# A change to a kernel

A Trainium2 kernel in raw Bass. Each change is traced through the code before it is run; then its result is given, and at the end why.

## The inputs

From the reference program:

~~~python
D_MODEL = 1024
BATCH = 1
SEQ = 256
DEPTH = 1
HEAD_DIM = 64
N_HEADS_A = D_MODEL // (2 * HEAD_DIM)
N_HEADS_B = D_MODEL // (2 * HEAD_DIM)
WIDTH_A = N_HEADS_A * HEAD_DIM
WIDTH_B = N_HEADS_B * HEAD_DIM
MIX_WIDTH = WIDTH_A + WIDTH_B
N_IDX_HEADS = 8
IDX_DIM = 64
TOPK_MAX = 256
D_FF = 2816
N_BUCKETS = 32
MAX_DISTANCE = 128
SPARSE_BLOCK = 32
SB_BLOCK = 128
N_SUBLAYERS = 3
N_MOD = 3 * N_SUBLAYERS
EPS = 1e-6
IN_SIZES = [WIDTH_A, WIDTH_A, WIDTH_A, N_IDX_HEADS * IDX_DIM, IDX_DIM, N_IDX_HEADS,
            WIDTH_B, WIDTH_B, WIDTH_B]
IN_COLS = sum(IN_SIZES)
IN_SPLITS = list(np.cumsum(IN_SIZES)[:-1])
FOURIER_GROUPS = 4
FOURIER_WIDTH = D_MODEL // 2
FOURIER_GROUP_DIM = FOURIER_WIDTH // FOURIER_GROUPS
MLA_HEADS = 8
QK_NOPE_DIM = 64
QK_ROPE_DIM = 32
V_HEAD_DIM = (D_MODEL // 2) // MLA_HEADS
Q_LORA_RANK = 384
KV_LORA_RANK = 256
Q_BLOCK = 128
ROPE_THETA = 10000.0
NORM_EPS = 1e-6
N_ADA = 9
SPLIT_1 = FOURIER_WIDTH
SPLIT_2 = SPLIT_1 + Q_LORA_RANK
def setup_inputs(seed=0):
    out = dict(first_inputs(seed))
    for name, value in second_inputs(seed + 1).items():
        if name != "x":
            out[name + "_2"] = value
    return out
def setup_inputs(seed=0):
    import zlib
    import numpy as np
    out = dict(_drawn_inputs(seed))
    spreads = {}
    factors = {'g_out_a': 5.218,
     'g_out_b': 5.179,
     'ada_b_2': 4.914,
     'ffn1_norm_2': 8.0,
     'mix_norm_2': 8.0,
     'q_norm_2': 8.0,
     'w_q_up_2': 8.0,
     'kv_norm_2': 8.0,
     'w_kv_up_2': 3.713,
     'w_mla_out_2': 3.765,
     'ffn2_norm_2': 55.033,
     'final_norm_2': 8.753}
    for name, (base, spread) in spreads.items():
        noise = np.random.default_rng([zlib.crc32(name.encode()), seed]).standard_normal(out[name].shape)
        drawn = base * np.exp(spread * noise) if base else spread * noise
        out[name] = __import__('jax').numpy.asarray(drawn.astype(out[name].dtype))
    for name, factor in factors.items():
        out[name] = (out[name] * factor).astype(out[name].dtype)
    return out
~~~

## The kernel

This version passes the check below. Parts that the changes do not touch are left out, as marked.

~~~python
import itertools
from contextlib import ExitStack
import concourse.bass as bass
from concourse import mybir
F32 = mybir.dt.float32
F32R = mybir.dt.float32r
I32 = mybir.dt.int32
ALU = mybir.AluOpType
ACT = mybir.ActivationFunctionType
AX = mybir.AxisListType
P = 128
D = 1024
S = 256
T = S // P
KD = D // P
F = 2816
FC = 256
NC = F // FC
# ... lines 19 to 24 stand in the diff
DH = 64
Q = 32
CAUSAL = 384
TOPK = 64
BUCKETS = 32
EPS = 1e-6
# ... lines 31 to 42 left out
def program(nc, a, out):
    ctx = ExitStack()
    with ctx:
        def sb(name, shape, dt=F32):
# ... lines 47 to 53 stand in the diff
        assert nc.sbuf_base == nT_at + 4 * KD * S
        nT_both = sb("nT_both", [P, KD, 2, S], F32R)
        nT_hi, nT_lo = nT_both[:, :, 0, :], nT_both[:, :, 1, :]
        w_raw = sb("w_raw", [P, 3, PIECE])
        w_hi = sb("w_hi", [P, 3, PIECE], F32R)
        w_lo = sb("w_lo", [P, 3, PIECE], F32R)
        sil = sb("sil", [P, 2, S])
        h_act = sb("h_act", [P, 2, S])
        hT_hi = sb("hT_hi", [P, 2, S], F32R)
        hT_lo = sb("hT_lo", [P, 2, S], F32R)
        gate = sb("gate", [P, 2, D])
# ... lines 65 to 74 left out
        ident = sb("ident", [P, P])
# ... lines 76 to 79 left out
        mod_col = sb("mod_col", [P, 6, 2, KD])
        c_in = sb("c_in", [P, 2, KD])
        c_act = sb("c_act", [P, 2, KD])
        stat = sb("stat", [P, 64])
        minus_half = sb("minus_half", [P, 4])
# ... lines 85 to 90 left out
        ps = ctx.enter_context(nc.psum_tensor("ps", [P, 8, NB], F32))
# ... lines 92 to 138 left out
        bias = nT
# ... lines 140 to 153 left out
        raw_loaded = [sem(f"raw_loaded{s}") for s in range(4)]
        hi_ready = [sem(f"hi_ready{s}") for s in range(4)]
        lo_ready = [sem(f"lo_ready{s}") for s in range(4)]
        w_used = [sem(f"w_used{s}") for s in range(4)]
# ... lines 158 to 161 left out
        pool_step = sem("pool_step")
# ... lines 163 to 171 left out
        first_sum, first_mods, first_hi, first_lo = map(
# ... lines 173 to 184 left out
        sq_done = sem("sq_done")
        ki_sq = sem("ki_sq")
        rms_done = sem("rms_done")
        y_ready = sem("y_ready")
        gated_first = sem("gated_first")
        n_tr = sem("n_tr")
        n_ready = sem("n_ready")
        n_act = sem("n_act")
        h_half = sem("h_half")
        n_hi = sem("n_hi")
        n_lo = sem("n_lo")
        h_done = sem("h_done")
# ... lines 197 to 203 left out
        fsq_done = sem("fsq_done")
# ... lines 205 to 239 left out
        STAGES = ["F0", "M1", "F1", "F2", "M2", "F3"]
# ... lines 241 to 248 left out
        NORM = {"F0": 0, "M1": 1, "F1": 2, "F2": 3, "M2": 4, "F3": 5, "end": 6}
# ... lines 250 to 266 left out
        gates = {
# ... lines 268 to 270 left out
            "F3": [(0, b2[8 * D:9 * D], 0, None, 0.5)],
        }
        n_gates = {"F0": 0, "F1": 2, "F2": 4, "F3": 5}
        n_vecs = {"F0": 4, "F1": 7, "F2": 8, "F3": 9}
        gate_uses = {"F0": (0, 1), "M1": (1, 1), "F1": (0, 2), "F2": (0, 3), "M2": (1, 2), "F3": (0, 4)}
        def fold_bank(group):
            if group in FOLDS[:4]:
                return (0, 1, 4, 5)[FOLDS.index(group)]
            return 7 if group.endswith("late") else 3
        def gate_bank(group):
            return 6 if group.endswith("late") else 2
# ... lines 282 to 287 stand in the diff
        gain_at = {1: (0, 80), 2: (0, 88), 3: (1, 72), 4: (1, 80), 5: (1, 88)}
        w_in = a["w_in"][0].rearrange("(k p) n -> p k n", p=P)
        w_in2 = a["w_in_2"][0].rearrange("(k p) n -> p k n", p=P)
# ... lines 291 to 299 left out
        AFTER = {"F0": "M1", "M1": "F1", "F1": "F2", "F2": "M2", "M2": "F3", "F3": "end"}
        POST = {"F0": 0, "M1": 1, "F1": 2}
        RMS = [f"F0 {t}" for t in range(T)]
        for stage, after in AFTER.items():
            if stage == "M1":
                RMS += ["index keys", "M1 out b", "M1 out a"]
            if stage == "M2":
                RMS += ["q latent", "kv latent"]
# ... lines 308 to 314 stand in the diff
        TRB = {"F0": 0, "M1": 8, "O1": 16, "F1": 20, "F2": 28, "M2": 36, "O2": 44, "F3": 48}
        def pairs_of(f):
            return HALF_PAIRS if f == "F0" else ALL_PAIRS
        def on_act(f):
            if f == "F0":
                return [(1, pair, i) for pair in range(PAIRS) for i in range(2)]
            return [] if f in ("O1", "O2") else ON_ACT
# ... lines 322 to 325 left out
        def pair_count(f, t, pair):
            return TRB[f] + pairs_of(f).index((t, pair)) + 1
# ... lines 328 to 331 left out
        def cols_ready(e, f, t, pair):
            by_act = [j for j, at in enumerate(on_act(f)) if at[:2] == (t, pair)]
            by_dve = [j for j, at in enumerate(on_dve(f)) if at[:2] == (t, pair)]
            if by_act:
                e.wait_ge(n_act, acts_to(f) + by_act[-1] + 1)
            if by_dve:
                e.wait_ge(n_ready, n_base(f) + by_dve[-1] + 1)
        def h_parts(f):
            return (NC + 1) * FFN.index(f)
        def squares(f, t):
            return 1 + t if f == "F0" else T + 4 * (NORM[f] - 1) + 2 * t + 2
        def raw(s, n=PIECE):
            return e_raw[:, 0:n] if s == SLOT_E else w_raw[:, s, 0:n]
        def hi(s, n=PIECE):
            return e_hi[:, 0:n] if s == SLOT_E else w_hi[:, s, 0:n]
        def lo(s, n=PIECE):
            return e_lo[:, 0:n] if s == SLOT_E else w_lo[:, s, 0:n]
        def norm_bank(f, t, pair):
            if f == "F0":
                return 4 + t + 2 * (pair // 2)
            if f in ("F1", "F3"):
# ... lines 353 to 362 stand in the diff
        def gate_up(f, half, c):
            first = isinstance(c, int) and c == 0
            if half:
# ... lines 366 to 402 left out
        def used(e, piece):
            e.wait_ge(w_used[piece[0]], piece[1] + 1)
# ... lines 405 to 414 left out
        def rms_ready(e, name):
            e.wait_ge(rms_done, RMS.index(name) + 1)
# ... lines 417 to 419 left out
        def probs_ready(e, h):
            if h in PT_DVE:
                e.wait_ge(pT_dve, PT_DVE.index(h) + 1)
            else:
                e.wait_ge(pT_out, [g for g in range(H) if g not in PT_DVE].index(h) + 1)
        def output_ready(e, stage, t, n):
            if t == 0 or (stage[0] == "F" and n == 0):
                e.wait_ge(out_bank, OUT0[stage] + 2 * t + n + 1)
            else:
                used(e, last_out[stage][n])
        block = ctx.enter_context(nc.Block())
        @block.sync
        def _(sp):
# ... lines 433 to 438 left out
            def load(s, use, parts):
                raw_free(s, use)
                for dst, src in parts:
                    sp.dma_start(dst, src).then_inc(raw_loaded[s], 16)
# ... lines 443 to 447 left out
            def load_gu(f, half, c):
# ... lines 449 to 452 left out
                for g, w in enumerate((wg, wu)):
                    src = w.rearrange("(k p) n -> p k n", p=P)[:, 4 * half:4 * half + 4, bass.ds(c * FC, FC)]
                    sp.dma_start(dst[:, :, g, :], src).then_inc(raw_loaded[s], 16)
# ... lines 456 to 524 left out
            def load_opener(half):
                s, _ = gate_up("F0", half, 0)
                dst = raw(s).rearrange("p (k g n) -> p k g n", g=2, n=FC)
                for part in range(2):
                    k = slice(2 * part, 2 * part + 2)
                    for g, w in enumerate(ffn_w["F0"][:2]):
                        cols = w.rearrange("(k p) n -> p k n", p=P)[:, 4 * half:4 * half + 4, 0:FC]
                        sp.dma_start(dst[:, k, g, :], cols[:, k]).then_inc(raw_loaded[s] if part else part_loaded, 16)
            for j in range(4):
                load_first(0, j)
            for t in range(T):
                sp.dma_start(x_res[:, t, :], a["x"][0, t * P:(t + 1) * P, :]).then_inc(x_loaded, 16)
# ... lines 537 to 540 left out
            for j in range(KD):
                if j in ON_DVE[0]:
                    sp.wait_ge(first_sum, j + 1)
                else:
                    sp.wait_ge(fold_mm, FOLDS.index("rows 0") + 1)
                load_first(1, j)
            sp.wait_ge(first_hi, 1)
# ... lines 548 to 579 left out
            for i in range(1, len(GROUPS1)):
                for half in (1, 0):
                    group1(i, half)
                if i == KI + 1:
                    sp.wait_ge(n_lo, TRB["M1"] + 2 * PAIRS)
                    pitch, rows = H * CAUSAL, P // H
                    for p0 in range(0, P, rows):
                        skew = bass.AP(toe_dram.tensor, toe_dram.offset + P - 1 - p0, [[pitch - 1, rows], [CAUSAL, H], [1, S]])
                        sp.dma_start(bias[p0:p0 + rows, :, :], skew).then_inc(bias_loaded, 16)
# ... lines 589 to 597 left out
            sp.wait_ge(h_done, 2 * NORM["M2"])
# ... lines 599 to 607 left out
            ffn_loads("F3", nothing, nothing)
            sp.wait_ge(lo_ready[SLOT_E], E0["F3"] + 1)
            sp.dma_start(last_gain, a["final_norm_2"].rearrange("(a n) -> a n", a=1).broadcast_to([P, D]))\
                .then_inc(x_loaded, 16)
            for t in range(T):
                sp.wait_ge(y_ready, 24 + 2 * t + 1)
                sp.dma_start(out[0, t * P:(t + 1) * P, :], y_row[:, t, :]).then_inc(out_stored, 16)
            sp.wait_ge(out_stored, 16 * T)
        @block.gpsimd
# ... lines 617 to 623 stand in the diff
                               pattern=[[-1, P]], channel_multiplier=1).then_inc(const_ready, 1)
            def rms(name, dst, ss, s, v, more=None):
                pool.wait_ge(s, v)
                if more is None:
# ... lines 628 to 637 stand in the diff
                for t in range(T):
                    if stage in POST:
                        rms(f"post {stage} {t}", stat[:, 10 + t:11 + t], stat[:, 56 + 2 * t:57 + 2 * t], fsq_done,
                            4 * POST[stage] + 2 * t + 2, stat[:, 57 + 2 * t:58 + 2 * t])
                    norm_rms(AFTER[stage], t)
            def spread_gate(f, i):
                n = n_gates[f] + i
                pool.wait_ge(gate_small, n + 1)
                pool.dma_start(gate_dram[n].rearrange("(r q) -> r q", q=Q), gate_row[:, i, :]).then_inc(gate_stored, 16)
# ... lines 647 to 653 stand in the diff
            boundary("F0")
            rms("index keys", stat[:, 14:16], stat[:, 12:14], ki_sq, 1)
            spread_gate("F0", 1)
# ... lines 657 to 687 left out
            pool.wait_ge(sq_done, squares("end", 1) - 1)
            pool.tensor_scalar(stat[:, 1:2], stat[:, 1:2], EPS, None, ALU.add).then_inc(pool_step, 1)
            pool.wait_ge(sq_done, squares("end", 1))
            pool.tensor_tensor(stat[:, 9:10], stat[:, 5:6], minus_half[:, 0:1], ALU.pow).then_inc(rms_done, 1)
            made.append("end 1")
            assert made == RMS
        @block.scalar
        def _(act):
            copy = lambda o, i: act.activation(o, i, ACT.Copy)
            def split_hi(s, use, n=PIECE):
                act.wait_ge(raw_loaded[s], use * 32 + 32)
                wait(act, w_used[s], use)
                copy(hi(s, n), raw(s, n)).then_inc(hi_ready[s], 1)
            def norm_square(f, t):
                if f == "F0":
# ... lines 703 to 708 stand in the diff
                    act.activation(y_row[:, t, cols], x_res[:, t, cols], ACT.Square, scale=D ** -0.5,
                                   accum_out=stat[:, 2 * n + t:2 * n + t + 1]).then_inc(sq_done, 1)
# ... lines 711 to 716 stand in the diff
                        for i in mine:
                            k = 2 * j + i
                            act.activation(nT[:, k, cols], norm_at(f, t, j, i), ACT.Identity,
                                           scale=mod_col[:, NORM[f], 0, k:k + 1], bias=mod_col[:, NORM[f], 1, k:k + 1]).then_inc(n_act, 1)
                    cols_ready(act, f, t, j)
# ... lines 722 to 731 stand in the diff
            def boundary(stage, then=lambda: None):
                f = AFTER[stage]
                if stage in POST:
                    output_squares(stage, 0)
                norm_square(f, 0)
                if stage in POST:
                    output_squares(stage, 1)
                if f == "end":
                    act.wait_ge(gained, 1)
                    rms_ready(act, "end 0")
                    act.activation(y_row[:, 0, :], gained_x(0, 0, D), ACT.Copy, scale=stat[:, 8:9]).then_inc(y_ready, 1)
                    act.wait_ge(h_half, 2 * NORM[f])
                    act.activation(y_row[:, 1, 0:NB], x_res[:, 1, 0:NB], ACT.Square, scale=D ** -0.5,
                                   accum_out=stat[:, 1:2]).then_inc(sq_done, 1)
                    act.wait_ge(gained, 2)
                    rms_ready(act, "end 1")
                    act.activation(y_row[:, 1, 0:NB], gained_x(1, 0, NB), ACT.Copy, scale=stat[:, 9:10]).then_inc(y_ready, 1)
# ... lines 749 to 754 left out
            def body(f, c, extra=None):
                i = FFN.index(f) * NC
                split_hi(*down_piece(f, c - 1))
                if isinstance(c, int) and c == 1:
                    act.wait_ge(row_tr, FFN.index(f) + 1)
                    copy(hT_hi[:].rearrange("p j n -> p (j n)"), ps[:, turned_bank(f), :]).then_inc(ht_hi, 1)
                else:
                    act.wait_ge(h_ready, c + i)
                    copy(hT_hi[:], h_act[:]).then_inc(ht_hi, 1)
# ... lines 764 to 766 left out
                if wide(f, c):
                    act.wait_ge(gate_mm, wide_at(f, c))
                    act.wait_ge(h_ready, c + i)
                    copy(sil[:], ps[:, 0:2, S:2 * S]).then_inc(g_rest, 1)
# ... lines 771 to 774 left out
                    copy(h_act[:], ps[:, 2:4, S:2 * S]).then_inc(u_rest, 1)
# ... lines 776 to 782 left out
            def row_silu_out(f):
                i = FFN.index(f)
                act.wait_ge(row_mm, STAGES.index(f) + 1)
# ... lines 786 to 788 left out
            def ffn(f, next_e=None, next_b=None, n=PIECE):
                row_silu_out(f)
                if f != "F0":
                    split_hi(*gate_up(f, 1, 1))
                body(f, 1)
                if f == "F0":
                    used(act, down_piece(f, 0))
# ... lines 796 to 806 stand in the diff
                act.wait_ge(c_loaded, 16 * i + 16)
                act.activation(c_act[:, i], c_in[:, i], ACT.Silu).then_inc(c_ready, 1)
            load_c(0)
# ... lines 810 to 824 left out
            copy(toe_rows, ps[:, 0, 0:CAUSAL]).then_inc(toe_sb, 1)
# ... lines 826 to 828 left out
            for t in range(T):
                rms_ready(act, f"F0 {t}")
                act.activation(y_row[:, t, :], x_res[:, t, :], ACT.Copy, scale=stat[:, 8 + t:9 + t]).then_inc(y_ready, 2)
            def opener_hi(half, c):
                s, use = gate_up("F0", half, c)
                act.wait_ge(raw_loaded[s] if c else part_loaded, 32 if c else 32 * half + 32)
                copy(hi(s)[:, 0:D], raw(s)[:, 0:D]).then_inc(first_hi, 1)
                act.wait_ge(raw_loaded[s], use * 32 + 32)
                copy(hi(s)[:, D:PIECE], raw(s)[:, D:PIECE]).then_inc(hi_ready[s], 1)
# ... lines 838 to 850 left out
            def row_group(g, i):
                used(act, piece1(0 if g else 1, g))
                for t in range(T):
                    copy(v_row[:, i, t, :], ps[:, 2 * (g % 2) + t, :]).then_inc(grp_out, 1)
            def out_square(half, i, t, s):
                act.wait_ge(s, t + 1)
                wait(act, osq_done, 2 * i + t - 1)
                act.activation(x_junk(t), y_row[:, t, half * NB:(half + 1) * NB], ACT.Square, scale=NB ** -0.5,
                               accum_out=stat[:, 4 + 2 * i + t:5 + 2 * i + t]).then_inc(osq_done, 1)
# ... lines 860 to 878 left out
            for h in range(H):
                act.wait_ge(z_mm, h + 1)
                act.activation(e_sb[:, h, :], ps[:, 4 + h % 4, 0:CAUSAL], ACT.Abs, scale=DH ** -0.5).then_inc(z_abs, 1)
            split_hi(*piece1(0, 5))
            act.wait_ge(z_abs, H)
            act.activation(e_sb[:], e_sb[:], ACT.Exp, scale=-1.0).then_inc(z_ln, 1)
            act.wait_ge(z_ln, 1)
            for half in range(2):
                heads = slice(HALF * half, HALF * half + HALF)
                act.activation(e_sb[:, heads], e_sb[:, heads], ACT.Ln, bias=1.0).then_inc(z_ln, 1)
# ... lines 889 to 895 left out
            for h in range(H):
                if h == 4:
                    split_hi(*out1[1, 1])
                for t in range(T):
                    act.wait_ge(lmax_ready, h + 1)
                    cols = slice(0, S) if t else slice(S, CAUSAL)
                    act.activation(u_sb[:, h, cols], u_sb[:, h, cols], ACT.Exp,
                                   bias=stat[:, 16 + 2 * h + t:17 + 2 * h + t],
                                   accum_out=trig[:, 0, t, h:h + 1]).then_inc(p_exp, 1)
# ... lines 905 to 944 left out
            def lat_squares(at, n, junk, first):
                act.wait_ge(grp_out, 14 + (4 if first else 6))
                for t in range(T):
                    wait(act, lat_sq, t if first else T + t)
                    act.activation(x_junk(junk)[:, 0:n], lat[:, t, at:at + n], ACT.Square, scale=n ** -0.5,
                                   accum_out=stat[:, 4 + 2 * junk + t:5 + 2 * junk + t]).then_inc(lat_sq, 1)
# ... lines 951 to 963 left out
            act.activation(trig[:, 2], trig[:, 0], ACT.Sin, scale=0.5).then_inc(trig_done, 1)
            def cu_evict(j):
                act.wait_ge(cu_mm, j + 1)
                copy(cu[:, 2 * j:2 * j + 2, :], ps[:, j, :].rearrange("p (g n) -> p g n", n=S)).then_inc(cu_out, 1)
            act.wait_ge(lat_out, 2)
            copy(hT_hi[:], h_act[:]).then_inc(lat_hi, 1)
            cu_evict(0)
            act.wait_ge(lat_out, 5)
            copy(xq_hi, nT[:, 0:3, :]).then_inc(lat_hi, 1)
# ... lines 973 to 977 left out
            for t in range(T):
                for n in range(2):
                    copy(kv_row[:, t, n * NB:(n + 1) * NB], ps[:, 4 + 2 * t + n, :]).then_inc(up_out, 1)
# ... lines 981 to 987 left out
            copy(fr_hi, nT[:, 4:8, :]).then_inc(f_hi, 1)
# ... lines 989 to 998 left out
            for h in range(H):
# ... lines 1000 to 1002 left out
                for t in range(T):
                    act.activation(prob4[:, h % 4, t * S:(t + 1) * S], ps[:, 4 + h % 3, t * S:(t + 1) * S], ACT.Exp,
                                   bias=stat[:, 16 + 2 * h + t:17 + 2 * h + t],
                                   accum_out=trig[:, 0, t, h:h + 1]).then_inc(s_exp, 1)
# ... lines 1007 to 1010 left out
            copy(om_hi, heads_T).then_inc(om_split_hi, 1)
            hi2("mla 1")
            hi2("out 0 0")
            def y_hi(j):
                act.wait_ge(n_ready, n_base("O2") + 2 * j + 2)
                copy(nT_hi[:, 2 * j:2 * j + 2, :], nT[:, 2 * j:2 * j + 2, :]).then_inc(n_hi, 1)
# ... lines 1017 to 1030 left out
        def _(dve):
# ... lines 1032 to 1036 left out
            def split_lo(s, use, n=PIECE):
                dve.wait_ge(hi_ready[s], use + 1)
                dve.tensor_tensor(lo(s, n), raw(s, n), hi(s, n).bitcast(F32), ALU.subtract).then_inc(lo_ready[s], 1)
            def lo_begin(s, use, n):
                dve.wait_ge(hi_ready[s], use + 1)
                dve.tensor_tensor(lo(s, n), raw(s, n), hi(s, n).bitcast(F32), ALU.subtract)
            def lo_rest(s, n):
                dve.tensor_tensor(lo(s)[:, n:PIECE], raw(s)[:, n:PIECE], hi(s)[:, n:PIECE].bitcast(F32), ALU.subtract)\
                    .then_inc(lo_ready[s], 1)
            def norm_row(f, t):
                rms_ready(dve, f"{f} {t}")
                for cols in ((slice(0, 2 * P), slice(2 * P, D)) if t == 0 else (slice(0, NB), slice(NB, D))):
# ... lines 1049 to 1055 stand in the diff
                    k = 2 * pair + i
                    dve.tensor_scalar(nT[:, k, t * P:(t + 1) * P], norm_at(f, t, pair, i),
                                      cols[:, 0, k:k + 1], cols[:, 1, k:k + 1], ALU.mult, ALU.add).then_inc(n_ready, 1)
# ... lines 1059 to 1064 stand in the diff
                                         apply_transpose=True)
            def fold_all(group):
                f = group.split()[0]
# ... lines 1068 to 1074 left out
            def mods_out(f):
                dve.wait_ge(fold_mm, FOLDS.index(f) + 1)
# ... lines 1077 to 1087 left out
            def gate_out(group, i):
# ... lines 1089 to 1091 left out
                dve.wait_ge(fold_mm, FOLDS.index(group) + 1)
# ... lines 1093 to 1116 left out
            def body(f, c, mods=False, hook=None, extra=None):
# ... lines 1118 to 1124 left out
                dve.tensor_tensor(hT_lo[:], h, hT_hi[:].bitcast(F32), ALU.subtract).then_inc(ht_lo, 1)
# ... lines 1126 to 1135 left out
                if wide(f, c):
                    dve.wait_ge(g_rest, wide_at(f, c))
                    dve.tensor_tensor(sil[:], ps[:, 0:2, 0:S], sil[:], ALU.add).then_inc(g_sum, 1)
                    dve.wait_ge(u_rest, wide_at(f, c))
                    dve.tensor_tensor(h_act[:], ps[:, 2:4, 0:S], h_act[:], ALU.add).then_inc(u_sum, 1)
# ... lines 1141 to 1160 left out
            def ffn(f, next_e=None):
# ... lines 1162 to 1173 left out
                body(f, NC - 2, hook=lambda: fold_all(f))
                body(f, NC - 1, hook=lambda: outs(f), extra=next_e)
                for j in range(2):
# ... lines 1177 to 1183 stand in the diff
                if n == 0 and t == 0:
                    dve.wait_ge(gate_loaded[gate_uses[stage][0]], 16 * gate_uses[stage][1])
                cols = slice(n * NB, (n + 1) * NB)
                return dve.tensor_tensor(y_row[:, t, cols], ps[:, output_at(stage, t) + n, :], gate[:, gate_uses[stage][0], cols], ALU.mult)
            def updated(stage, t, n):
                v = slice(n * NB, (n + 1) * NB)
                if stage in POST:
                    ins = dve.scalar_tensor_tensor(x_res[:, t, v], y_row[:, t, v], stat[:, 10 + t:11 + t], x_res[:, t, v],
                                                   ALU.mult, ALU.add)
                else:
                    ins = dve.tensor_tensor(x_res[:, t, v], x_res[:, t, v], y_row[:, t, v], ALU.add)
                ins.then_inc(h_done if n else h_half, 1)
# ... lines 1196 to 1206 left out
            def second_residual(stage, between):
                dve.wait_ge(gated_first, STAGES.index(stage) + 1)
                if stage in POST:
# ... lines 1210 to 1215 left out
                updated(stage, 1, 0)
                link(gated(stage, 1, 1))
                between()
# ... lines 1219 to 1230 stand in the diff
                    dve.wait_ge(h_done, 2 * NORM[f] - 1)
                    dve.tensor_tensor(gained_x(0, 0, D), x_res[:, 0, :], last_gain, ALU.mult).then_inc(gained, 1)
                    n0, n1 = slice(0, NB), slice(NB, D)
                    link(gated(stage, 1, 0))
                    updated(stage, 1, 0)
                    dve.wait_ge(h_half, 2 * NORM[f])
                    dve.tensor_tensor(gained_x(1, 0, NB), x_res[:, 1, n0], last_gain[:, n0], ALU.mult).then_inc(gained, 1)
# ... lines 1238 to 1244 stand in the diff
                    dve.scalar_tensor_tensor(y_row[:, 1, n1], x_res[:, 1, n1], stat[:, 9:10], last_gain[:, n1],
                                             ALU.mult, ALU.mult).then_inc(y_ready, 1)
                    return
# ... lines 1248 to 1266 left out
            def first_rows(half, js):
                for j in js:
# ... lines 1269 to 1273 left out
                    dve.wait_ge(first_sum, len(ON_DVE[0]) * half + ON_DVE[half].index(j))
                    dve.scalar_tensor_tensor(first_sums, row, c, first_sums, ALU.mult, ALU.add).then_inc(first_sum, 1)
# ... lines 1276 to 1279 left out
            def first_folded(half):
                k = slice(4 * half, 4 * half + 4)
                group = f"first {half}"
                dve.wait_ge(fold_mm, FOLDS.index(group) + 1)
# ... lines 1284 to 1289 left out
            def first_out(half):
# ... lines 1291 to 1293 left out
                dve.scalar_tensor_tensor(mod_col[:, 0, 0, k], mod_col[:, 0, 0, k], 1.0,
                                         vec_col[:, 0, 72 + 4 * half:76 + 4 * half], ALU.add, ALU.mult).then_inc(first_mods, 1)
            def opener_lo(half, c):
                s, use = gate_up("F0", half, c)
                dve.wait_ge(first_hi, OPENERS.index((half, c)) + 1)
                dve.tensor_tensor(lo(s)[:, 0:D], raw(s)[:, 0:D], hi(s)[:, 0:D].bitcast(F32), ALU.subtract).then_inc(first_lo, 1)
                dve.wait_ge(hi_ready[s], use + 1)
# ... lines 1301 to 1572 left out
            dve.tensor_tensor(fr_lo, nT[:, 4:8, :], fr_hi.bitcast(F32), ALU.subtract).then_inc(f_lo, 1)
# ... lines 1574 to 1601 left out
            def gate_ya(n):
                s, use = piece2(f"fourier {n}")
                dve.wait_ge(w_used[s], use + 1)
# ... lines 1605 to 1607 left out
            def gate_yb(n):
                s, use = piece2(f"mla {n}")
                dve.wait_ge(w_used[s], use + 1)
# ... lines 1611 to 1614 left out
                dve.tensor_tensor(v, v, sig[:, :, n * NB:(n + 1) * NB], ALU.add).then_inc(yb_out, 1)
# ... lines 1616 to 1619 left out
            dve.tensor_tensor(om_lo, heads_T, om_hi.bitcast(F32), ALU.subtract).then_inc(om_split_lo, 1)
# ... lines 1621 to 1624 left out
            def y_out(j):
                dve.wait_ge(n_tr, TRB["O2"] + j + 1)
                for i in range(2):
                    dve.tensor_copy(nT[:, 2 * j + i, :], ps[:, 6 + j % 2, i * S:(i + 1) * S]).then_inc(n_ready, 1)
            def y_lo(j):
                dve.wait_ge(n_hi, TRB["O2"] + j + 1)
                k = slice(2 * j, 2 * j + 2)
                dve.tensor_tensor(nT_lo[:, k, :], nT[:, k, :], nT_hi[:, k, :].bitcast(F32), ALU.subtract).then_inc(n_lo, 1)
# ... lines 1633 to 1649 left out
        def _(pe):
# ... lines 1651 to 1656 left out
            def norm_transposes(f, t, pairs=range(PAIRS)):
                for pair in pairs:
                    if f != "F0" and t == 0:
                        if pair < 2:
                            pe.wait_ge(y_ready, 4 * NORM[f] + pair + 1)
                    elif pair % 2 == 0:
                        pe.wait_ge(y_ready, 4 * NORM[f] + 2 * t + pair // 2 + 1)
# ... lines 1664 to 1673 stand in the diff
            def row_group(s, out_banks, n, first_norm=None, k_at=None, nk=4, x=None, start=None, stop=None, tiles=range(T), ks=None):
                for k in ks or range(nk):
                    kk = k_at + k
                    norm_waits(first_norm, tiles, kk)
                    for t in tiles:
                        xh, xl = x or (nT_hi, nT_lo)
                        last = mm3(out_banks[t], xh[:, kk, t * P:(t + 1) * P], xl[:, kk, t * P:(t + 1) * P],
                                   hi(s)[:, k * n:(k + 1) * n], lo(s)[:, k * n:(k + 1) * n],
                                   start=(k == 0 and bool(start)), stop=(k == nk - 1 and bool(stop)))
                return last
# ... lines 1684 to 1700 left out
            def gate_up_half(f, half, c, mid=None, each=None):
                s, use = gate_up(f, half, c)
                weights(s, use)
                if not wide(f, c):
                    col_group(s, half, 2 if isinstance(c, int) and c == 1 else 0, mid=mid, mid_at=2, each=each).then_inc(w_used[s], 1)
# ... lines 1706 to 1719 left out
                last.then_inc(w_used[s], 1)
# ... lines 1721 to 1724 left out
            def body(f, c, mid=None, first=None):
# ... lines 1726 to 1728 left out
                elif wide(f, c):
                    pe.wait_ge(row_silu, 2 * FFN.index(f) + 2)
# ... lines 1731 to 1739 left out
            def downs(f, c):
                i = FFN.index(f) * NC
# ... lines 1742 to 1744 left out
                begin = isinstance(c, int) and c == 1
                for t in range(T):
                    for j in range(2):
# ... lines 1748 to 1759 stand in the diff
                    for j in range(2):
                        for n in range(2):
                            last = down_tile(s0, hT_hi, hT_lo, t, j, n, False, False)
                    weights(s1, use1)
                    for n in range(2):
                        for j in range(2):
                            if n == 0:
# ... lines 1767 to 1777 stand in the diff
                    if n == 0:
                        last.then_inc(out_bank, 1)
            def first_tile(f, s, o, n, half, pairs):
                for pair in pairs:
                    blocks = [(2 * pair + i, slice((2 * pair + i - 4 * half) * n, (2 * pair + i - 4 * half + 1) * n)) for i in range(2)]
                    pe.wait_ge(n_hi, pair_count(f, 0, pair))
                    for kk, cols in blocks:
                        pe.matmul(o, nT_hi[:, kk, 0:P], hi(s)[:, cols], start=(kk == 0), stop=False, skip_group_check=True)
                        pe.matmul(o, nT_hi[:, kk, 0:P], lo(s)[:, cols], start=False, stop=False, skip_group_check=True)
                    pe.wait_ge(n_lo, pair_count(f, 0, pair))
                    for kk, cols in blocks:
                        last = pe.matmul(o, nT_lo[:, kk, 0:P], hi(s)[:, cols], start=False, stop=(kk == KD - 1), skip_group_check=True)
# ... lines 1790 to 1796 stand in the diff
                        o = [ps[:, b, 0:n] for b in banks]
                        if t:
                            row_group(s, o, n, f, 4 * half, start=(half == 0), stop=(half == 1), tiles=(t,)).then_inc(w_used[s], 1)
                            continue
                        if half:
                            first_tile(f, s, o[0], n, 1, [2])
                            norm_transposes(f, 1)
# ... lines 1804 to 1806 left out
            def row_transposes(f):
                pe.wait_ge(h_ready, NC * FFN.index(f) + 1)
# ... lines 1809 to 1834 left out
            def opening():
                def rows_of(half):
# ... lines 1837 to 1844 left out
                    pe.wait_ge(first_hi, 2 * half + 1)
                    pe.wait_ge(n_hi, pair_count("F0", 0, pairs[0]))
                    products(0, 0, nT_hi, hi)
                    pe.wait_ge(hi_ready[s], use + 1)
                    pe.wait_ge(n_hi, pair_count("F0", 0, pairs[1]))
                    products(0, 1, nT_hi, hi)
                    for part in range(2):
                        pe.wait_ge(n_lo, pair_count("F0", 0, pairs[part]))
# ... lines 1853 to 1855 left out
                    for part in range(2):
                        pe.wait_ge(n_hi, pair_count("F0", 1, pairs[part]))
# ... lines 1858 to 1864 left out
                    for part in range(2):
                        pe.wait_ge(n_lo, pair_count("F0", 1, pairs[part]))
                        last = products(1, part, nT_lo, hi)
                    last.then_inc(w_used[s], 1)
                def cols_of(half, mid=None, each=None):
# ... lines 1870 to 1875 left out
                    col_group(s, half, 2, mid=between, mid_at=2, each=each).then_inc(w_used[s], 1)
# ... lines 1877 to 1890 left out
            def ffn(f):
# ... lines 1892 to 1894 left out
                    first_rows(f, [gate_up(f, half, 0) for half in range(2)], NB, [row_bank(f, t) for t in range(T)])
                    body(f, 1, mid=lambda: row_transposes(f))
                with pe.Fori(2, NC - 2) as c:
# ... lines 1898 to 1904 stand in the diff
            pe.wait_ge(const_ready, 2)
            pe.wait_ge(rel_ready, 1)
# ... lines 1907 to 1910 left out
            for b in range(2):
                last = pe.transpose(ps[:, 7, b * P:b * P + VECS[b]], vec_rows[0:VECS[b], b, :], ident[0:VECS[b], 0:VECS[b]])
# ... lines 1913 to 1929 left out
            def group_half(g, half, mid=None):
                s, use = piece1(half, g)
                weights(s, use)
                col_group(s, half, 2 * (g % 2), None, 1 if g >= KI else 0, mid).then_inc(w_used[s], 1)
            def value_half(g, half):
                s, use = piece1(half, g)
                weights(s, use)
                row_group(s, [ps[:, 2 * (g % 2) + t, :] for t in range(T)], NB, None, 4 * half,
                          start=(half == 1), stop=(half == 0)).then_inc(w_used[s], 1)
# ... lines 1939 to 1945 left out
            last.then_inc(w_used[ki_piece[0]], 1)
# ... lines 1947 to 2056 left out
            banks = [[ps[:, output_at("M1", t) + n, :] for t in range(T)] for n in range(2)]
# ... lines 2058 to 2169 left out
            def gate_rows(k):
# ... lines 2171 to 2173 left out
                if k == 3:
                    last.then_inc(w_used[s], 1)
            def linear2(name, banks, x, ks=range(4)):
# ... lines 2177 to 2179 left out
                if 3 in ks:
                    last.then_inc(w_used[s], 1)
# ... lines 2182 to 2209 left out
            def y_transposes(half):
                pe.wait_ge(yb_out, half + 1)
                for j in range(2):
# ... lines 2213 to 2219 left out
                    last.then_inc(n_tr, 1)
            y_transposes(0)
            linear2("mla 1", (4, 5), (om_hi, om_lo), (2, 3))
            banks = [[ps[:, output_at("M2", t) + n, :] for t in range(T)] for n in range(2)]
            pe.wait_ge(ya_out, 2)
            pe.wait_ge(n_lo, TRB["O2"] + 2)
            for n in range(2):
                s, use = piece2(f"out 0 {n}")
                weights(s, use)
                row_group(s, banks[n], NB, None, 0, start=True).then_inc(w_used[s], 1)
                if n == 0:
                    y_transposes(1)
            pe.wait_ge(n_lo, TRB["O2"] + 4)
            for t in range(T):
# ... lines 2234 to 2239 stand in the diff
    import math
    import numpy as np
# ... lines 2242 to 2276 left out
~~~

## The check

Each version is built for the chip and then run in the instruction-level simulator with its race detector on. The run must end, and the outputs must be finite and agree with the reference within bounds. A version can fail by a data race, a semaphore race, a deadlock, NaN or inf, wrong values, a read of memory that it has not written, or a refusal by the build. The simulator fills memory that was never written with NaN and refuses most reads of bytes that still belong to an earlier tile.

## Change 1, to the kernel above

~~~diff
--- before.py
+++ after.py
@@ -19,6 +19,7 @@
 NB = 512
 PIECE = 2048
 LO_CUT = 1408
+HI_CUT = 512
 OUT_CUT = 704
 H = 8
 HALF = H // 2
@@ -47,7 +48,8 @@
             return ctx.enter_context(nc.sbuf_tensor(name, shape, dt))
         def sem(name):
             return ctx.enter_context(nc.semaphore(name))
-        x_res = sb("x_res", [P, T, D])
+        x_and_eps = sb("x_and_eps", [P, T, D + 8])
+        x_res = x_and_eps[:, :, 8:D + 8]
         y_row = sb("y_row", [P, T, D])
         nT_at = -(-nc.sbuf_base // 32) * 32
         nT = sb("nT", [P, KD, S])
@@ -282,6 +284,8 @@
         n_ada = {"F0": 0, "F1": 8, "F2": 16, "F3": 24}
         ON_DVE = [[0, 1, 2, 3, 4, 5, 6], [0, 1, 3, 4, 5, 6]]
         ON_PE = [[7], [2, 7]]
+        TURNED_EARLY = ["M2", "F3"]
+        NEXT_B = ["F0", "F1", "F2"]
         OPENERS = [(half, c) for half in range(2) for c in range(2)]
         def folded_to(group):
             return len([g for g in FOLDS[:FOLDS.index(group) + 1] if not g.startswith("rows")])
@@ -308,7 +312,8 @@
             for t in range(T):
                 RMS += [f"post {stage} {t}"] * (stage in POST) + [f"{after} {t}"]
         PAIRS = KD // 2
-        ON_ACT = [(0, 0, 0), (0, 1, 0), (0, 1, 1), (1, 0, 0), (1, 0, 1), (1, 1, 0), (1, 1, 1)]
+        ON_ACT = [(0, 1, 0), (0, 1, 1), (1, 0, 0), (1, 0, 1), (1, 1, 0), (1, 1, 1)]
+        ON_BOTH = [(f, 0) for f in ("M1", "F2", "M2", "F3")]
         ALL_PAIRS = [(t, p) for t in range(T) for p in range(PAIRS)]
         HALF_PAIRS = [(t, 2 * half + p) for half in range(2) for t in range(T) for p in range(2)]
         NORMS = ["F0", "M1", "O1", "F1", "F2", "M2", "O2", "F3"]
@@ -353,10 +358,12 @@
                 return ((4, 5, 6, 7), (2, 3, 4, 5))[t][pair]
             return ((4, 5, 2, 3), (6, 7, 4, 5))[t][pair]
         def norm_at(f, t, pair, i):
-            if f != "F0" and (t, pair, i) == (0, 0, 1):
-                return ps[:, 1, 0:P]
             at = (2 * (pair % 2) if f == "F0" else 0) + i
             return ps[:, norm_bank(f, t, pair), at * P:(at + 1) * P]
+        def turned_twice(f, t, pair):
+            return f != "F0" and (t, pair) == (0, 0)
+        def second_at(i):
+            return ps[:, 1, i * P:(i + 1) * P]
         def wait(e, s, v):
             if not (isinstance(v, int) and v <= 0):
                 e.wait_ge(s, v)
@@ -617,7 +624,8 @@
         def _(pool):
             pool.memset(ones[:], 1.0).then_inc(pool_step, 1)
             pool.memset(minus_half[:], -0.5).then_inc(pool_step, 1)
-            pool.wait_ge(pool_step, 2)
+            pool.memset(x_and_eps[:, 0, 7:8], (EPS * D) ** 0.5).then_inc(pool_step, 1)
+            pool.wait_ge(pool_step, 3)
             pool.affine_select(out=ident[:], in_=ones[:], compare_op=ALU.is_equal, fill=0.0, base=0,
                                pattern=[[-1, P]], channel_multiplier=1).then_inc(const_ready, 1)
             pool.affine_select(out=tri[:], in_=ones[:], compare_op=ALU.is_ge, fill=0.0, base=0,
@@ -628,10 +636,16 @@
                     pool.tensor_scalar(ss, ss, EPS, None, ALU.add).then_inc(pool_step, 1)
                 else:
                     pool.tensor_scalar(ss, ss, more, EPS, ALU.add, ALU.add).then_inc(pool_step, 1)
-                pool.wait_ge(pool_step, 3 + len(made))
+                adds.append(name)
+                pool.wait_ge(pool_step, 3 + len(adds))
                 pool.tensor_tensor(dst, ss, minus_half[:, 0:dst.shape[1]], ALU.pow).then_inc(rms_done, 1)
                 made.append(name)
             def norm_rms(f, t):
+                if (f, t) in ON_BOTH:
+                    pool.wait_ge(sq_done, squares(f, t))
+                    pool.tensor_tensor(stat[:, 8:9], stat[:, 2:3], minus_half[:, 0:1], ALU.pow).then_inc(rms_done, 1)
+                    made.append(f"{f} {t}")
+                    return
                 rms(f"{f} {t}", stat[:, 8 + t:9 + t], stat[:, t:t + 1], sq_done, squares(f, t),
                     None if f == "F0" else stat[:, 2 + t:3 + t])
             def boundary(stage):
@@ -647,7 +661,7 @@
                 pool.wait_ge(gate_stored, 16 * (n + 1))
                 buf = gates[f][i][2]
                 pool.dma_start(gate[:, buf, :], gate_dram[n:n + 1].broadcast_to([P, D])).then_inc(gate_loaded[buf], 16)
-            made = []
+            made, adds = [], []
             for t in range(T):
                 norm_rms("F0", t)
             spread_gate("F0", 0)
@@ -703,6 +717,11 @@
                     act.wait_ge(x_loaded, 16 * T)
                     act.activation(y_row[:, t, :], x_res[:, t, :], ACT.Square, scale=D ** -0.5, accum_out=stat[:, t:t + 1]).then_inc(sq_done, 1)
                     return
+                if (f, t) in ON_BOTH:
+                    act.wait_ge(h_half, 2 * NORM[f] - 1)
+                    act.activation(y_row[:, 0, 0:NB], x_and_eps[:, 0, 7:NB + 7], ACT.Square, scale=D ** -0.5,
+                                   accum_out=stat[:, 0:1]).then_inc(sq_done, 1)
+                    return
                 for n in range(2):
                     act.wait_ge(h_done if n else h_half, 2 * NORM[f] - 1 + t)
                     cols = slice(n * NB, (n + 1) * NB)
@@ -711,6 +730,13 @@
             def norm_hi(f, t, pairs):
                 for j in pairs:
                     cols = slice(t * P, (t + 1) * P)
+                    if turned_twice(f, t, j):
+                        act.wait_ge(n_tr, pair_count(f, t, j))
+                        for k in range(2):
+                            last = act.activation(nT_hi[:, k, cols], second_at(k), ACT.Identity,
+                                                  scale=mod_col[:, NORM[f], 0, k:k + 1], bias=mod_col[:, NORM[f], 1, k:k + 1])
+                        last.then_inc(n_hi, 1)
+                        continue
                     mine = [i for i in range(2) if (t, j, i) in on_act(f)]
                     if mine:
                         act.wait_ge(n_tr, pair_count(f, t, j | 1 if f == "F0" else j))
@@ -722,10 +748,7 @@
                     copy(nT_hi[:, 2 * j:2 * j + 2, cols], nT[:, 2 * j:2 * j + 2, cols]).then_inc(n_hi, 1)
             def output_squares(stage, t):
                 for n in range(2):
-                    if t and n == 0:
-                        act.wait_ge(gated_first, STAGES.index(stage) + 1)
-                    else:
-                        output_ready(act, stage, t, n)
+                    output_ready(act, stage, t, n)
                     junk = x_junk(0) if t and n == 0 else y_row[:, t, n * NB:(n + 1) * NB]
                     act.activation(junk, ps[:, output_at(stage, t) + n, :], ACT.Square, scale=D ** -0.5,
                                    accum_out=stat[:, 56 + 2 * t + n:57 + 2 * t + n]).then_inc(fsq_done, 1)
@@ -796,11 +819,16 @@
                 with act.Fori(2, NC - 1) as c:
                     body(f, c)
                 body(f, NC - 1, extra=next_e and (*next_e, n))
+                if next_b:
+                    s, use = next_b
+                    act.wait_ge(raw_loaded[s], use * 32 + 32)
+                    act.wait_ge(w_used[s], use)
+                    copy(hi(s)[:, 0:HI_CUT], raw(s)[:, 0:HI_CUT]).then_inc(first_hi, 1)
                 act.wait_ge(h_ready, NC * (FFN.index(f) + 1))
                 for j in range(2):
                     copy(nT_hi[:, j, :], h_act[:, j, :]).then_inc(ht_hi, 1)
                 if next_b:
-                    split_hi(*next_b, n)
+                    copy(hi(s)[:, HI_CUT:PIECE], raw(s)[:, HI_CUT:PIECE]).then_inc(hi_ready[s], 1)
             def load_c(i):
                 act.dma_start(c_in[:, i, :], a[("c", "c_2")[i]].rearrange("a (p j) -> (a p) j", j=KD)).then_inc(c_loaded, 16)
             def silu_c(i):
@@ -1049,7 +1077,7 @@
                     dve.tensor_scalar(y_row[:, t, cols], x_res[:, t, cols], stat[:, 8 + t:9 + t], None, ALU.mult).then_inc(y_ready, 1)
             def norm_cols(f, t, pair):
                 cols = mod_col[:, NORM[f]]
-                dve.wait_ge(n_tr, pair_count(f, t, pair))
+                dve.wait_ge(n_tr, pair_count(f, t, pair + 1 if turned_twice(f, t, pair) else pair))
                 for i in range(2):
                     if (t, pair, i) in on_act(f):
                         continue
@@ -1059,6 +1087,8 @@
             def norm_lo(f, t, pair):
                 k, c = slice(2 * pair, 2 * pair + 2), slice(t * P, (t + 1) * P)
                 dve.wait_ge(n_hi, pair_count(f, t, pair))
+                if turned_twice(f, t, pair):
+                    cols_ready(dve, f, t, pair)
                 dve.tensor_tensor(nT_lo[:, k, c], nT[:, k, c], nT_hi[:, k, c].bitcast(F32), ALU.subtract).then_inc(n_lo, 1)
             def fold(acc, at, dst):
                 return dve.tensor_reduce(dst, acc[:, at:at + D].rearrange("p (r q) -> p r q", q=Q), AX.X, ALU.add,
@@ -1177,7 +1207,7 @@
                     dve.wait_ge(ht_hi, NC + h_parts(f) + j)
                     dve.tensor_tensor(nT_lo[:, j, :], h_act[:, j, :], nT_hi[:, j, :].bitcast(F32), ALU.subtract).then_inc(ht_lo, 1)
             def gated(stage, t, n):
-                if stage in POST and (t, n) != (1, 0):
+                if stage in POST:
                     dve.wait_ge(fsq_done, 4 * POST[stage] + 2 * t + n + 1)
                 else:
                     output_ready(dve, stage, t, n)
@@ -1219,12 +1249,28 @@
                 updated(stage, 1, 1)
             def boundary(stage, next_b=None):
                 f = AFTER[stage]
-                if next_b:
+                if stage in NEXT_B:
+                    s, use = next_b
+                    dve.wait_ge(first_hi, len(OPENERS) + NEXT_B.index(stage) + 1)
+                    dve.tensor_tensor(lo(s)[:, 0:HI_CUT], raw(s)[:, 0:HI_CUT], hi(s)[:, 0:HI_CUT].bitcast(F32), ALU.subtract)
+                    dve.wait_ge(hi_ready[s], use + 1)
+                    lo_rest(s, HI_CUT)
+                elif next_b:
                     lo_begin(*next_b, LO_CUT)
                 residual(stage)
-                if next_b:
+                if stage == "M1":
+                    lo_rest(next_b[0], LO_CUT)
+                if (f, 0) in ON_BOTH:
+                    rest = slice(NB - 1, D)
+                    dve.wait_ge(sq_done, squares(f, 0) - 1)
+                    dve.wait_ge(h_done, 2 * NORM[f] - 1)
+                    dve.tensor_tensor_reduce(out=y_row[:, 1, rest], in0=x_res[:, 0, rest], in1=x_res[:, 0, rest], op0=ALU.mult,
+                                             op1=ALU.add, scale=1.0 / D, scalar=stat[:, 0:1], accum_out=stat[:, 2:3]).then_inc(sq_done, 1)
+                if stage == "M2":
                     lo_rest(next_b[0], LO_CUT)
                 if f != "end":
+                    if (f, 0) in ON_BOTH:
+                        dve.wait_ge(sq_done, squares(f, 0))
                     gated(stage, 1, 0).then_inc(gated_first, 1)
                 if f == "end":
                     dve.wait_ge(x_loaded, 16 * T + 16)
@@ -1238,7 +1284,7 @@
                     link(gated(stage, 1, 1))
                     updated(stage, 1, 1)
                     dve.wait_ge(h_done, 2 * NORM[f])
-                    dve.wait_ge(pool_step, 2 + len(RMS))
+                    dve.wait_ge(pool_step, 3 + len(RMS) - len(ON_BOTH))
                     dve.tensor_tensor_reduce(out=y_row[:, 1, n1], in0=x_res[:, 1, n1], in1=x_res[:, 1, n1], op0=ALU.mult, op1=ALU.add,
                                              scale=1.0 / D, scalar=stat[:, 1:2], accum_out=stat[:, 5:6]).then_inc(sq_done, 1)
                     rms_ready(dve, "end 1")
@@ -1664,10 +1710,15 @@
                     b = norm_bank(f, t, pair)
                     if f != "F0" and t and b in (4, 5):
                         cols_ready(pe, f, 0, b - 4)
+                    if turned_twice(f, t, pair):
+                        for k in range(2):
+                            last = pe.transpose(second_at(k), y_row[:, 0, k * P:(k + 1) * P], ident[:])
+                        last.then_inc(n_tr, 1)
                     for i in range(2):
                         k = 2 * pair + i
                         last = pe.transpose(norm_at(f, t, pair, i), y_row[:, t, k * P:(k + 1) * P], ident[:])
-                    last.then_inc(n_tr, 1)
+                    if not turned_twice(f, t, pair):
+                        last.then_inc(n_tr, 1)
             def norm_waits(first_norm, tiles, kk):
                 if first_norm is not None and kk % 2 == 0:
                     pe.wait_ge(n_lo, pair_count(first_norm, max(tiles), kk // 2))
@@ -1748,12 +1799,12 @@
                         for n in range(2):
                             last = down_tile(s, hT_hi, hT_lo, t, j, n, begin and j == 0, False)
                 last.then_inc(w_used[s], 1)
-            def last_downs(f):
+            def last_downs(f, turn=None):
                 i = FFN.index(f) * NC
                 (s0, use0), (s1, use1) = down_piece(f, NC - 2), down_piece(f, NC - 1)
                 for t in range(T):
                     if t:
-                        last_tile(((s0, use0), (s1, use1)))
+                        last_tile(((s0, use0), (s1, use1)), turn)
                         return
                     weights(s0, use0)
                     pe.wait_ge(ht_lo, NC - 1 + h_parts(f))
@@ -1767,11 +1818,13 @@
                                 pe.wait_ge(ht_lo, NC + h_parts(f) + j)
                             last = down_tile(s1, nT_hi, nT_lo, t, j, n, False, j == 1)
                         last.then_inc(out_bank, 1)
-            def last_tile(pieces):
+            def last_tile(pieces, turn):
                 for n in range(2):
                     for (s, use), (xh, xl), is_last in zip(pieces, ((hT_hi, hT_lo), (nT_hi, nT_lo)), (False, True)):
                         weights(s, use)
                         for j in range(2):
+                            if turn and n and is_last and j == 1:
+                                turn()
                             last = down_tile(s, xh, xl, 1, j, n, False, is_last and j == 1)
                         if n:
                             last.then_inc(w_used[s], 1)
@@ -1790,7 +1843,7 @@
                 return last
             def first_rows(f, pieces, n, banks):
                 for t in range(T):
-                    if t == 0:
+                    if t == 0 and f not in TURNED_EARLY:
                         norm_transposes(f, t)
                     for half, (s, use) in enumerate(pieces):
                         weights(s, use)
@@ -1898,7 +1951,7 @@
                     body(f, c)
                 body(f, NC - 2)
                 body(f, NC - 1, first=lambda: sum_folds(f))
-                last_downs(f)
+                last_downs(f, (lambda: norm_transposes("M2", 0)) if AFTER[f] in TURNED_EARLY else None)
             def spin(n):
                 for _ in range(n):
                     pe.matmul(ps[:, 2, 0:P], ident[:], ones[:], start=True, stop=True, skip_group_check=True)
@@ -2234,6 +2287,11 @@
                 for n in range(2):
                     s, use = piece2(f"out 1 {n}")
                     weights(s, use)
+                    if t and n:
+                        row_group(s, banks[n], NB, None, 4, tiles=(t,), ks=range(3))
+                        norm_transposes("F3", 0)
+                        row_group(s, banks[n], NB, None, 4, stop=True, tiles=(t,), ks=[3]).then_inc(w_used[s], 1)
+                        continue
                     row_group(s, banks[n], NB, None, 4, stop=True, tiles=(t,)).then_inc(w_used[s] if t else out_bank, 1)
             ffn("F3")
 def onehot_buckets():
~~~

### Trace

1. Hunks in order.
- HI_CUT = 512 is added.
- `x_and_eps` is [P, T, D+8] and `x_res` becomes its columns 8 to D+8, 64 bytes per partition more.
- TURNED_EARLY and NEXT_B are added; ON_ACT loses (0,0,0); ON_BOTH = M1, F2, M2, F3 at t = 0.
- `norm_at`, `turned_twice`, `second_at`: PSUM bank 1, columns 0 to 255.
- Pool: epsilon memset, `pool_step` bases, `adds`, a short `norm_rms`.
- Scalar: `norm_square` for ON_BOTH writes stat 0; `norm_hi` reads bank 1; `output_squares` loses the `gated_first` wait; `ffn` splits the next piece and raises `first_hi`.
- Vector: `norm_cols`, `norm_lo`, `gated`, and `boundary` with a reduce into `y_row[:, 1, rest]` and stat 2; end-stage `pool_step` constant.
- Tensor: double transposes, early transposes in `last_tile` and in the last M2 output piece.

2. Layout. The growth is 2 * 8 * 4 = 64 bytes, and `nT_at` is recomputed from `sbuf_base` after `y_row`, so the assert keeps its meaning. The only new bytes read are column 7 of t = 0, which Pool writes by `pool.memset(x_and_eps[:, 0, 7:8], ...)`. Does anything order the Scalar read after it? Pool waits `pool_step` 3 before later work, and the first ON_BOTH square needs `h_half`, far downstream of `const_ready` and the F0 norms. Ordered.

3. Arithmetic of the split square. Scalar squares columns 7 to 518, namely epsilon and x elements 0 to 510. The epsilon term is ((EPS*D)**0.5 * D**-0.5)**2 = EPS. Vector covers `slice(NB - 1, D)`, elements 511 to 1023, seeded with stat 0, into stat 2. All 1024 elements appear once.

4. `pool_step`. Three memsets give 3; the first add makes 4, and Pool waits 3 + len(adds) = 4. At the end, all RMS entries except four ON_BOTH ones have an add, and Vector waits 3 + len(RMS) - 4. The counts agree.

5. `sq_done`. For M1, `squares("M1", 0)` = 2 + 0 + 0 + 2 = 4. F0 leaves 2, Scalar makes 3, Vector waits 3 and makes 4, Pool waits 4. Could a t = 1 square supply the 4? It waits `h_half` 2, which follows `gated(stage, 1, 0)`, and that follows Vector's own wait for 4. No ambiguity.

6. Split of the next piece. Openers raise `first_hi` to 4; F0, F1 and F2 make 5, 6, 7. Vector waits 4 + index + 1, the same values. It subtracts columns 0:512, waits `hi_ready`, then `lo_rest` does 512:2048. Scalar waits for the load and `w_used` before its first part. The split closes.

7. Double transposes. The group for pair 0 writes bank 1 and increments `n_tr`, then writes `norm_at`. Vector waits for the pair 1 count. The skill's TensorE page says matmuls complete in program order, so pair 0's second set is finished too. Scalar's bank 1 read is away from the later banks of `norm_at`. `norm_lo` adds `cols_ready` for Vector's own nT writes. The helper totals `acts_to` and `n_base` are left out, and the printed lists derive from ON_ACT.

8. Early transposes. In F2 the turn runs before the last down tile for j = 1, which reads `nT_hi`/`nT_lo` as the activation. Can Scalar's `norm_hi("M2", 0, 0)` overwrite it? That writes columns 0 to 127, while the remaining tile is t = 1, columns 128 to 255. Disjoint. In the M2 output piece the remaining product is kk = 7, t = 1, also disjoint. The progress condition is that `gated("F2", 1, 0)` waits `out_bank`, incremented after n = 0 and before the turn. `norm_row`'s call position is left out; no printed line closes a cycle.

9. Removed wait. Formerly Scalar, for t = 1 and n = 0, waited `gated_first`, so everything Vector did up to `gated(stage, 1, 0)` preceded the t = 1 squares. Now it only has `output_ready(act, stage, t, n)`, a wait on `out_bank` or `w_used`, both raised by the tensor engine. Vector's `gated` for (1, 0) now waits `fsq_done` 4 * POST + 3, which keeps the PSUM bank from being read by both. But what of the SBUF scratch destinations?

10. Scalar's scratch for t = 1, n = 1 is `y_row[:, t, n * NB:(n + 1) * NB]`, that is row 1 columns 512 to 1023. The new Vector reduce writes `out=y_row[:, 1, rest]`, row 1 columns 511 to 1023. At the boundary after F0, POST contains F0 and ON_BOTH contains ("M1", 0), so both run.

11. Scalar order there: `output_squares("F0", 0)`, `norm_square("M1", 0)` (`sq_done` 3), `output_squares("F0", 1)` (`fsq_done` 3, then 4). Vector order: `residual`, wait `sq_done` 3, wait `h_done` 1, reduce (`sq_done` 4), wait 4, then `gated(1, 0)` with `fsq_done` 3. The (1, 1) square lies after `sq_done` 3 on Scalar, so Vector's wait for 3 does not cover it. The first printed Vector wait for `fsq_done` 4 is in `gated(stage, 1, 1)`, after the reduce.

12. Is the opposite order given? Scalar's (1, 1) square waits `used(e, last_out[stage][n])`, raised by `last_tile`. For F0 `turn` is None, since AFTER["F0"] = "M1" is not in TURNED_EARLY, and its inputs need `ht_lo`/`ht_hi` and `lo_ready`, raised before the boundary. Nothing there follows the reduce. Could `residual`, partly left out, cover it? It precedes the reduce, and its visible role is t = 0, whose `fsq_done` values are 1 and 2. So the two writes are unordered in both directions.

13. The same happens after F1 for F2. For M1 to F1 there is no reduce; for F2 and M2 there are no output squares. Both values are scratch and `gated(1, 1)` overwrites them later, so numbers would survive; the conflict itself is a data race on SBUF for the detector.

14. Weighing: counters, epsilon, early transposes and layout close on the printed lines. The fault met first is at the boundary F0 to M1: Scalar's square scratch and Vector's reduce scratch overlap in `y_row[:, 1, 512:1024]` once the `gated_first` wait is gone. The forecast is a data race, with remaining doubt in the hidden body of `residual` and in how strictly the detector treats two scratch writes.

Verdict before the run: it fails with a data race (chance of passing: 17 in 100).

### Result

The version failed with a data race.

~~~text
RaceCondition: Single-core race (core 0)
WRITE(y_row) without proper synchronization with prior op WRITE(y_row) which is DVE instruction #147, but this WRITE is only synchronized with DVE instructions through #145.
Prior Instruction I-2051 : DVE TENSOR_TENSOR_REDUCE wait:S[h_done]>=1 out=[dt.float32@y_row_set+1535:[[2048, 128], [1, 513]], dt.float32@stat_set+2:[[64, 128], [1, 1]]] in=[dt.float32@x_and_eps_set+519:[[2064, 128], [1, 513]], dt.float32@x_and_eps_set+519:[[2064, 128], [1, 513]], dt.float32@stat_set:[[64, 128], [1, 1]], 0.0009765625] isa_opcode=174 verify=True op_name=TENSOR_TENSOR_REDUCE rd1_en=True subdim=0 shape=CustomDveShape.TTSS imm2=0.0 row=1 perf_max=0 stateful=False 
Current Instruction I-981 : ACT Activation wait:S[w_used0]>=11 out=[dt.float32@y_row_set+1536:[[2048, 128], [1, 512]], dt.float32@stat_set+59:[[64, 128], [1, 1]]] in=[dt.float32@ps_set+3584:[[4096, 128], [1, 512]], 0, 0.03125, 0] func=ActivationFunctionType.Square  update:S[fsq_done]++1
~~~

## Trying a fix

Steps 9 to 13 found this fault. DVE #147 is the reduce writing `y_row` from offset 1535, row 1 column 511; I-981 is Scalar's (1, 1) square from 1536 into stat 59, ordered only through DVE #145. It needs to wait for the reduce.

~~~diff
--- before.py
+++ after.py
@@ -750,4 +750,6 @@
                 for n in range(2):
                     output_ready(act, stage, t, n)
+                    if t and n and (AFTER[stage], 0) in ON_BOTH:
+                        act.wait_ge(sq_done, squares(AFTER[stage], 0))
                     junk = x_junk(0) if t and n == 0 else y_row[:, t, n * NB:(n + 1) * NB]
                     act.activation(junk, ps[:, output_at(stage, t) + n, :], ACT.Square, scale=D ** -0.5,
~~~

The reduce raises `sq_done` to `squares(AFTER[stage], 0)`, so both scratch writes are ordered after F0 and after F1. No cycle arises: the reduce waits only for Scalar's earlier norm square and `h_done`, and the next Scalar increment follows the wait. The (1, 0) square still starts without `gated_first`. No space or count changes. The remaining risk is a second fault in the early transposes or left-out lines; a pass is more likely than not. Chance of passing: 79 in 100.

The patched version passed the check.

The run confirms that the wait orders the two scratch writes without deadlock; the patched version was not run on a chip. The patch cures the race and gives up only the freedom of the (1, 1) square to run before the reduce or beside it, after F0 and after F1. The race itself asks for an order of the two writes and not for this one: the square before the reduce would be an order too. The (1, 0) square keeps the freedom that the change gave it. No run tested the wait after F1 alone, and no other printed place needs mending.

## Why change 1 failed

The rule comes from the message: even write against write on the same bytes needs an order. Before the change there was no reduce, and the `gated_first` wait held the t = 1 squares back. By the printed code the overlap is scratch: the accumulators are separate, and `gated(stage, 1, 1)` rewrites the shared columns after both writes. Only the checker objects; nothing was run on a chip.

The trace in hindsight. The forecast was right, and steps 10 to 12 decided it. The result settles the doubt of step 12 about the hidden part of `residual`: nothing there ordered the pair. It also settles that the checker objects to two scratch writes. Step 7 rested on left-out lines for `acts_to` and `n_base`, and step 8 for where `norm_row` is called; the patched version closes both for the simulator. The second site of step 13, after F1, was not reported. The patch covers it, since its condition holds for the stages F0 and F1, whose next norms are in ON_BOTH, and it adds no wait after M1, where there is no reduce.

To carry over. To carry over: when a change removes a cross-engine wait or adds an instruction with a throwaway output, compare the bytes written with those of every instruction, on another engine or on its own, that no remaining wait orders against it, write against write and scratch included.
